# Transformer block with convolution, pooling, gating, attention and routed experts

A Trainium2 kernel in Tile, and a series of changes to it. Each change is traced through the code, then its result is given.

The kernel streams weight units in plan order by DMA into `units`, a pool of 18 slots, splits most of them into `hi` and `lo` parts on ScalarE and VectorE, and multiplies them on TensorE into eight PSUM banks. `take` and `take_unit` advance a step counter; `post` delays the emptying of banks by some steps, and `bg` and `bg2` hold generators that `pull` advances between matmuls. In the expert phase 16 pairs of experts are run: `gather` selects rows into `xs`, `gate_up`, `hidden` and `down` compute a pair into `gy`, `put_weights` builds `wsel`, and `put_back` adds the weighted rows to `x`. A guarded block, `with tc.If(n_left > 0):`, handles tokens that did not fit. Data are ordered by tracked tile dependencies and slot releases; `issue_after` adds only ordering on one engine.

## The inputs

The reference program's inputs, by name, type and shape:

~~~text
x: float32 [1, 256, 1024]
p: float32 [1, 1, 256, 256]
g_mix_pre: float32 [1, 1024]
w_in: float32 [1, 1024, 8192]
w_sgu_s: float32 [1, 8, 128, 128]
b_sgu_s: float32 [1, 8, 128]
g_sgu_v: float32 [1, 1024]
b_sgu_v: float32 [1, 1024]
w_sgu_out: float32 [1, 1024, 1024]
w_dw: float32 [1, 31, 1, 1024]
b_dw: float32 [1, 1024]
g_conv_ln: float32 [1, 1024]
b_conv_ln: float32 [1, 1024]
w_conv_out: float32 [1, 1024, 1024]
w_pool: float32 [1, 4, 256, 256]
s_pool: float32 [1, 1024]
w_pool_out: float32 [1, 1024, 1024]
w_out: float32 [1, 1024, 1024]
g_mix_post: float32 [1, 1024]
g_ffn_pre: float32 [1, 1024]
w_ffn_in: float32 [1, 1024, 5632]
w_ffn_out: float32 [1, 2816, 1024]
g_ffn_post: float32 [1, 1024]
w_ple: float32 [1, 256, 1024]
w_ple_gate: float32 [1, 1024, 1024]
c_2: float32 [1, 1024]
w_ada_2: float32 [1, 1024, 6144]
b_ada_2: float32 [1, 6144]
g_mix_2: float32 [1, 1024]
w_in_2: float32 [1, 1024, 3072]
g_dil_out_2: float32 [1, 512]
g_sb_out_2: float32 [1, 512]
w_out_2: float32 [1, 1024, 1024]
g_ffn_2: float32 [1, 1024]
w_group_2: float32 [1, 1024, 4]
w_expert_2: float32 [1, 1024, 32]
w_gate_2: float32 [1, 32, 1024, 512]
w_up_2: float32 [1, 32, 1024, 512]
w_down_2: float32 [1, 32, 512, 1024]
g_final_2: float32 [1024]
~~~

## The kernel

This version passes the check below. Parts that the changes do not touch are left out, as marked.

~~~python
import math
from contextlib import ExitStack, contextmanager, nullcontext
import numpy as np
import concourse.bass as bass
import concourse.tile as tile
from concourse import mybir
from concourse._compat import with_exitstack
F32 = mybir.dt.float32
F32R = mybir.dt.float32r
BF16 = mybir.dt.bfloat16
AF = mybir.ActivationFunctionType
OP = mybir.AluOpType
AX = mybir.AxisListType
PSUM = bass.MemoryType.PSUM
EPS = 1e-6
NE = 32
NCOL = 128 + 128 + 64 + 32 + 256 + 64 + 32
NATT = 384 + 128 + 2
def _plan():
    seq = []
    seq += [("pz", g) for g in (3, 2)]
    seq += [("conv", j) for j in range(8)]
# ... lines 23 to 64 left out
ROW = [MOE0 + 6 * s[1] + {"eg": 0, "eu": 2, "ed": 4}[s[0]] + s[2] if i >= MOE0 else i
       for i, s in enumerate(PLAN)]
def _cols(w, c0, n):
    k = w.shape[0] // 128
    return w[:, c0 * 128:(c0 + n) * 128].reshape(k, 128, n, 128).transpose(1, 2, 0, 3)
# ... lines 70 to 114 left out
def _vec(v):
    return np.asarray(v).reshape(-1, 128).T
VECS = ["g_mix_pre", "g_mix_post", "g_ffn_pre", "g_ffn_post", "b_dw", "g_conv_ln", "b_conv_ln",
        "s_pool", "g_sgu_v", "b_sgu_v", "g_mix_2", "g_dil_out_2", "g_sb_out_2", "g_ffn_2", "g_final_2", "b_ada_2"]
VOFF = {}
# ... lines 120 to 123 left out
NVEC = _o
NPAR = NVEC + 8 * 31
def _shape_constants():
# ... lines 127 to 144 left out
    first = np.broadcast_to(np.tile(8 * (32 * np.arange(32, dtype=f) + 1), 2)[None], (128, 64))
# ... lines 146 to 172 left out
def bc(ap, shape):
    return ap.to_broadcast(shape)
NS = 18
NH = 8
ASIDE = (2, 5)
@with_exitstack
def block_kernel(ctx: ExitStack, tc: tile.TileContext, A, out):
    nc = tc.nc
    P = 128
    V, S, G, T = nc.vector, nc.scalar, nc.gpsimd, nc.tensor
    last = {}
    def act(out, in_, func, **k):
        ins = S.activation(out, in_, func, **k).ins
        last["act" if func in (AF.Copy, AF.Identity, AF.Square, AF.Abs) else "func"] = ins
        return ins
    def table(func):
        with tc.issue_after(last["func"]):
            S.preload_act_table(func)
    @contextmanager
    def later(ins):
        with tc.issue_after(ins) if ins is not None else nullcontext():
            yield
    def mm(*a, **k):
        last["mm"] = T.matmul(*a, **k).ins
    consts = ctx.enter_context(tc.tile_pool(name="consts", bufs=1))
    units = ctx.enter_context(tc.tile_pool(name="units", bufs=NS))
    tmp = ctx.enter_context(tc.tile_pool(name="tmp", bufs=2))
    first = ctx.enter_context(ExitStack())
    halves = first.enter_context(tc.tile_pool(name="halves", bufs=NH))
    tpool = [first.enter_context(tc.tile_pool(name="wide", bufs=8))]
    psum = ctx.enter_context(tc.tile_pool(name="psum", bufs=8, space=PSUM))
    ctx.enter_context(tc.manual_schedule(engines={mybir.EngineType.SP}))
    live = [0]
    def unit(name, dt=F32):
        live[0] += 1
        assert live[0] <= NS, (name, live)
        return units.tile([P, 2048], dt, name=name, tag="u")
    def free(n=1):
        live[0] -= n
    def ps(name="ps"):
        return psum.tile([P, 512], F32, name=name, tag="ps")
    def t512(name, dt=F32):
        return tpool[0].tile([P, 512], dt, name=name, tag="t")
    def t256(name, dt=F32, shape=(P, 256)):
        return tmp.tile(list(shape), dt, name=name, tag="r", bufs=4)
    def k8(t):
        return t.rearrange("p (k t) -> p k t", k=8)
    def k2v(t):
        return t.rearrange("p (k t) -> p k t", k=2)
    def flat(ap):
        return ap.rearrange("p k t -> p (k t)")
    def over2(r):
        return bc(r[:, None, :], [P, 2, 256])
    st = {"order": 3, "hold": [], "dma": 0, "conv": 0, "use": 0, "cap": 4, "ahead": 2}
    raw, split = {}, {}
    NU = len(PLAN)
    def is_ada(h):
        return h < 2 * NU and PLAN[h // 2][0] == "ada"
    def whole(u):
        if u < MOE0:
            return PLAN[u][0] == "v" or PLAN[u][0] == "conv" and PLAN[u][1] in (2, 5)
        m = u - MOE0
        return m < NU - MOE0 - 4 and m % 16 == 9
    def prefetch(upto=-1):
        while st["dma"] < NU and ((len(raw) < st["cap"] and live[0] < NS) or st["dma"] <= upto):
            u = st["dma"]
            raw[u] = unit("raw")
            n = 2 if u == 0 else 1
            for i in range(n):
                c = slice(i * 2048 // n, (i + 1) * 2048 // n)
                nc.sync.dma_start(raw[u][:, c], A["ws"][ROW[u]][:, c])
            st["dma"] += 1
    cond = {}
    def convert():
        h = st["conv"]
        u, i = divmod(h, 2)
        prefetch(u)
        r = raw[u][:, i * 1024:(i + 1) * 1024]
        if is_ada(h):
            col = 2 * PLAN[u][1] + i
            V.scalar_tensor_tensor(r, r, 1.0, cond["c"], op0=OP.mult, op1=OP.mult,
                                   accum_out=mod[:, col:col + 1])
        elif whole(u):
            split[h] = (r,)
        else:
            lo = halves.tile([P, 1024], F32R, name="lo", tag="h")
            hi = halves.tile([P, 1024], F32R, name="hi", tag="h")
            after = st["hold"].pop(0) if st["hold"] else (None, None)
            with later(after[0]):
                act(hi, r, AF.Copy)
            with later(after[1]):
                st["lo"] = V.tensor_sub(lo, r, hi).ins
            split[h] = (hi, lo)
        if i and not whole(u):
            raw.pop(u)
            free()
        st["conv"] += 1
    def convert_unit(parts=1):
        u = st["mconv"]
        prefetch(u)
        if whole(u):
            split[u] = (raw[u],)
        else:
            hi, lo = unit("hi", F32R), unit("lo", F32R)
            for i in range(parts):
                c = slice(i * 2048 // parts, (i + 1) * 2048 // parts)
                after = st["hold"].pop(0) if st["hold"] else (None, None)
                with later(after[0]):
                    st["hi"] = act(hi[:, c], raw[u][:, c], AF.Copy)
                with later(after[1]):
                    st["lo"] = V.tensor_sub(lo[:, c], raw[u][:, c], hi[:, c]).ins
            split[u] = (hi, lo)
            raw.pop(u)
            free()
        st["mconv"] += 1
    def take_unit(*name):
        u = st["use"]
        assert PLAN[u] == tuple(name), (PLAN[u], name)
        st["use"] = u + 1
        prefetch()
        while st["mconv"] <= min(u + 2, NU - 1):
            convert_unit()
        prefetch()
        for i in range(2):
            st["step"] += 1
            settle()
            pull(st["bg"])
            if not i:
                yield split.pop(u)
        if whole(u):
            raw.pop(u)
            free()
        else:
            free(2)
    def take(*name):
        u = st["use"]
        while PLAN[u][0] == "ada":
            u += 1
        assert PLAN[u] == tuple(name), (PLAN[u], name)
        st["use"] = u + 1
        for h in (2 * u, 2 * u + 1):
            n, k = h, st["ahead"]
            while k and n < 2 * NU - 1:
                n += 1
                k -= not is_ada(n)
            prefetch()
            while st["conv"] <= min(n, 2 * MOE0 - 1):
                convert()
            prefetch()
            st["step"] += 1
            settle()
            pull(st["bg"])
            yield split.pop(h)
        if whole(u):
            raw.pop(u)
            free()
    due = []
    st["step"] = 0
    def post(fn, n=1):
        due.append((st["step"] + n, fn))
    def settle(all_=False):
        while due and (all_ or min(d[0] for d in due) <= st["step"]):
            i = min(range(len(due)), key=lambda i: due[i][0])
            fn = due.pop(i)[1]
            with behind():
                fn()
    @contextmanager
    def behind():
        on = st["order"] == 1
        with later(st["hi"] if on else None), later(st["lo"] if on else None):
            yield
    def flush():
        settle(True)
    bg, bg2 = [], []
    st["bg"] = 1
    def pull_from(q, n):
        while q and n > 0:
            try:
                next(q[0])
                n -= 1
            except StopIteration:
                q.pop(0)
    def pull(n=1):
        with later(st["lo"] if st["order"] & 1 else None), later(last["mm"] if st["order"] & 2 else None), behind():
            pull_from(bg, n)
            pull_from(bg2, 1)
    def drain():
        while bg or bg2:
            pull(1000)
    x = k8(unit("x"))
    par = consts.tile([P, NPAR], F32, name="par")
    nc.scalar.dma_start(par, A["par"])
    for k in range(0, 8, 2):
        nc.sync.dma_start(x[:, k:k + 2], A["xt"][:, k:k + 2])
    prefetch()
    cst = consts.tile([P, NCOL], F32, name="cst")
    nc.sync.dma_start(cst, A["cst"])
    wr = consts.tile([P, 8, 36], F32, name="wr")
    nc.sync.dma_start(wr, A["wr"])
    mod = consts.tile([P, 48], F32, name="mod")
    aux1, aux2 = unit("aux1"), unit("aux2")
    swT = aux1[:, :1024].rearrange("p (h i) -> p h i", h=8)
    cnt = aux1[:, 1024:]
    rowb = aux2[:, 1024:]
    def everywhere(dst, src):
        nc.scalar.dma_start(dst, bass.AP(tensor=src.tensor, offset=src.offset, ap=[[0, P], [1, 1024]]))
    nc.sync.dma_start(cnt, A["cnt"])
    def vec(name, k=None):
        o = VOFF[name]
        return par[:, o:o + 8] if k is None else par[:, o + k:o + k + 1]
# ... lines 383 to 389 left out
    ones = consts.tile([P, P], F32, name="ones")
    V.memset(ones, 1.0 / 1024)
    epst = consts.tile([P, 1], F32, name="epst")
    V.memset(epst, EPS)
    one1 = consts.tile([P, P], F32, name="one1")
    V.memset(one1, 1.0)
    def split_act(src, hi, lo):
        act(hi, src, AF.Copy)
        V.tensor_sub(lo, src, hi)
    def square_sum(acc, src, first, last, wait=0, added=1):
        sq = t512("sq")
        st["sq"] = act(sq, src, AF.Square)
        j = st["nsq"] = 0 if first else st["nsq"] + 1
        if 0 < j < added:
            st["sqadd"] = V.tensor_tensor(st["sqs"], st["sqs"], sq, op=OP.add).ins
        else:
            st["sqs"] = sq
        if j + 1 < added:
            return
        sq = st["sqs"]
        def add():
            for i in range(2):
                mm(acc[:, :256], ones, sq[:, i * 256:(i + 1) * 256], start=j == added - 1 and i == 0,
                   stop=last and i == 1)
        if wait:
            post(add, wait)
        else:
            add()
    def rstd_of(acc, mult=1.0):
        r = t256("rstd")
        act(r, acc[:, :256], AF.Sqrt, bias=epst, scale=mult)
        V.reciprocal(r, r)
        return r
    def fm(dst, w, t0, xh, xl, ks, start=True, stop=True):
        if len(w) == 1:
            for i, k in enumerate(ks):
                mm(dst, w[0][:, (t0 + i) * 128:(t0 + i + 1) * 128], rs[3][:, k], start=start and i == 0,
                   stop=stop and i == len(ks) - 1)
            return
        hi, lo = w
        n = len(ks)
        for i, k in enumerate(ks):
            c = slice((t0 + i) * 128, (t0 + i + 1) * 128)
            mm(dst, hi[:, c], xh[:, k], start=start and i == 0, stop=False)
            mm(dst, hi[:, c], xl[:, k], start=False, stop=False)
            mm(dst, lo[:, c], xh[:, k], start=False, stop=stop and i == n - 1)
    K8 = list(range(8))
    def fm2(name, xh, xl, *unit_name):
        p = ps(name)
        for m, w in enumerate(take(*unit_name)):
            fm(p[:, m * 256:(m + 1) * 256], w, 0, xh, xl, K8)
        return p
    def fmk(name, xh, xl, names):
        banks = [ps(name) for _ in names]
        ws = [list(take(*u)) for u in names]
        for k in K8:
            for p, w in zip(banks, ws):
                for m, (hi, lo) in enumerate(w):
                    d = p[:, m * 256:(m + 1) * 256]
                    c = slice(k * 128, (k + 1) * 128)
                    mm(d, hi[:, c], xh[:, k], start=k == 0 and m == 0, stop=False, skip_group_check=True)
                    mm(d, lo[:, c], xh[:, k], start=False, stop=False, skip_group_check=True)
                    mm(d, hi[:, c], xl[:, k], start=False, stop=k == 7, skip_group_check=True)
        return banks
    def tm(dst, xh, xl, k0, start, stop, *unit_name):
        for m, w in enumerate(take(*unit_name)):
            for i in range(2):
                k = k0 + 2 * m + i
                c = slice(i * 512, (i + 1) * 512)
                a, z = start and k == k0, stop and k == k0 + 3
                for tt in range(2):
                    t = slice(tt * 128, (tt + 1) * 128)
                    if len(w) == 1:
                        mm(dst[tt], rs[3][:, k, t], w[0][:, c], start=a, stop=z)
                        continue
                    hi, lo = w
                    mm(dst[tt], xh[:, k, t], hi[:, c], start=a, stop=False)
                    mm(dst[tt], xl[:, k, t], hi[:, c], start=False, stop=False)
                    mm(dst[tt], xh[:, k, t], lo[:, c], start=False, stop=z)
    def normed_part(xt, gname, rstd, k2, hi, lo, t):
        t = flat(t[:, 2 * k2:2 * k2 + 2])
        for i in range(2):
            k = 2 * k2 + i
            V.scalar_tensor_tensor(t[:, i * 256:(i + 1) * 256], xt[:, k], vec(gname, k), rstd,
                                   op0=OP.mult, op1=OP.mult)
        split_act(t, flat(hi[:, 2 * k2:2 * k2 + 2]), flat(lo[:, 2 * k2:2 * k2 + 2]))
    def scaled(xt, gname, ks, hi, lo):
        for k in ks:
            act(hi[:, k], xt[:, k], AF.Copy, scale=vec(gname, k))
            V.scalar_tensor_tensor(lo[:, k], xt[:, k], vec(gname, k), hi[:, k], op0=OP.mult, op1=OP.subtract)
    acc = ps("ss")
    xgh, xgl = k8(unit("xgh", F32R)), k8(unit("xgl", F32R))
    scaled(x, "g_mix_pre", K8, xgh, xgl)
    plh, pll = k8(unit("plh", F32R)), k8(unit("pll", F32R))
    rs = []
    def first_rstd():
        for k2 in range(4):
            square_sum(acc, flat(x[:, 2 * k2:2 * k2 + 2]), k2 == 0, k2 == 3)
        rs.append(rstd_of(acc))
        rs.extend((k8(unit("nh", F32R)), k8(unit("nl", F32R)), k8(unit("hn"))))
        for k2 in range(4):
            post(lambda k2=k2: normed_part(x, "g_mix_pre", rs[0], k2, *rs[1:]), k2 + 1)
    post(first_rstd, 1)
    def pool_in(g, xh, xl, r=None):
        p = fm2("pz", xh, xl, "pz", g)
        def window():
            zp = k2v(t512("zp"))
            if r is not None:
                V.tensor_tensor(zp, k2v(p), over2(r[0]), op=OP.mult)
            else:
                act(flat(zp), p, AF.Copy)
            src = zp
            for d in range(g + 1):
                sh = 1 << d
                dst = k2v(t512("zs"))
                G.tensor_tensor(dst[:, :, sh:], src[:, :, sh:], src[:, :, :256 - sh], op=OP.add)
                G.tensor_copy(dst[:, :, :sh], src[:, :, :sh])
                src = dst
            t = t512("pt")
            G.tensor_tensor(k2v(t), src, over2(cnt[:, g * 256:(g + 1) * 256]), op=OP.mult)
            G.tensor_tensor(k2v(t), k2v(t), zp, op=OP.subtract)
            post(lambda: split_act(t, flat(plh[:, 2 * g:2 * g + 2]), flat(pll[:, 2 * g:2 * g + 2])), 4)
        post(window, 3 if r is not None and not r else 1)
    for g in (3, 2):
        pool_in(g, xgh, xgl, rs)
    free(2)
    while len(rs) < 4:
        settle(True)
    hnh, hnl, _ = rs[1:]
    ch, ca = k8(unit("ch")), k8(unit("ca"))
    def w_dw(j, k):
        return par[:, NVEC + 31 * j + k:NVEC + 31 * j + k + 1]
    def taps_aside(j):
        act(ca[:, j], ch[:, j], AF.Identity, bias=vec("b_dw", j), scale=w_dw(j, 30))
        for d in range(1, 31):
            t = t256("tap")
            act(t[:, :256 - d], ch[:, j, :256 - d], AF.Copy, scale=w_dw(j, 30 - d))
            G.tensor_tensor(ca[:, j, d:], ca[:, j, d:], t[:, :256 - d], op=OP.add)
            if d % 2 == 0:
                yield
    def taps(j):
        def w(k):
            return w_dw(j, k)
# ... lines 533 to 538 left out
    def mean_of(acc, sums):
        for j, t in enumerate(sums):
            for i in range(2):
                mm(acc[:, :256], ones, t[:, i * 256:(i + 1) * 256], start=j + i == 0, stop=j + i == 2)
    def conv_tail():
        while bg2:
            pull_from(bg2, 1000)
        free()
        m = ps("cm")
        c2 = [t512("c2") for i in range(2)]
        for i in range(2):
            G.tensor_tensor(c2[i], flat(ca[:, 2 * i:2 * i + 2]), flat(ca[:, 2 * i + 4:2 * i + 6]), op=OP.add)
        for _ in range(4):
            yield
# ... lines 553 to 580 left out
        for j2 in range(4):
            k = slice(2 * j2, 2 * j2 + 2)
            split_act(flat(ca[:, k]), flat(hi[:, k]), flat(lo[:, k]))
            if j2 % 2:
                yield
        free()
    st["bg"] = 4
    for j in range(8):
        p = fm2("pc", hnh, hnl, "conv", j)
        def gated(j=j, p=p):
            sg = t256("sg")
            act(sg, p[:, 256:], AF.Sigmoid)
            V.tensor_mul(ch[:, j], p[:, :256], sg)
            (bg2 if j in ASIDE else bg).append((taps_aside if j in ASIDE else taps)(j))
        post(gated)
    post(lambda: bg.append(conv_tail()), 1)
    st["bg"] = 1
    for g in (1, 0):
        pool_in(g, hnh, hnl)
    nc.scalar.dma_start(swT, A["sguw"])
    everywhere(rowb, A["sgub"])
    everywhere(aux2[:, :1024], A["cvec"])
    G.memset(swT[64:128, :, 0:64], 0.0)
    st["cap"] = 3
    vt = unit("vt").rearrange("p (t n) -> p t n", t=2)
    bn = tmp.tile([P, 2, 2, 6], F32, name="bn", tag="bn", bufs=1)
    for n in range(2):
        pv = [ps("pv"), ps("pv")]
        for k in range(2):
            tm(pv, hnh, hnl, 4 * k, k == 0, k == 1, "v", n, k)
        def value(n=n, pv=pv):
            for tt in range(2):
                c = slice(n * 512, (n + 1) * 512)
                act(vt[:, tt, c], pv[tt], AF.Gelu_apprx_tanh)
                V.bn_stats(bn[:, tt, n], vt[:, tt, c])
        post(value)
    free()
    ag = tmp.tile([P, 2, 2], F32, name="ag", tag="ag", bufs=1)
    mx = k8(unit("mx"))
    def value_norm():
        for tt in range(2):
            V.bn_aggr(ag[:, tt], bn[:, tt].rearrange("p a b -> p (a b)"))
        act(ag[:, :, 1:2], ag[:, :, 1:2], AF.Sqrt, bias=epst)
        V.reciprocal(ag[:, :, 1:2], ag[:, :, 1:2])
        for tt in range(2):
            V.tensor_scalar(vt[:, tt], vt[:, tt], ag[:, tt, 0:1], ag[:, tt, 1:2], op0=OP.subtract, op1=OP.mult)
# ... lines 627 to 632 left out
        def keep():
            for i in range(2):
                h = 2 * h2 + i
                V.scalar_tensor_tensor(mx[:, h].rearrange("p (n t) -> p n t", n=2),
                                       p[:, i * 256:(i + 1) * 256].rearrange("p (n t) -> p n t", n=2),
                                       vec("g_sgu_v", h), bc(rowb[:, None, h * 128:(h + 1) * 128], [P, 2, 128]),
                                       op0=OP.mult, op1=OP.add)
        post(keep)
    def row_bias(n):
        p = ps("rw")
        mm(p, one1, flat(swT[:, 4 * n:4 * n + 4]), start=True, stop=True)
        def keep():
            for h in range(4):
                c = slice((4 * n + h) * 128, (4 * n + h + 1) * 128)
                V.scalar_tensor_tensor(rowb[:, c], p[:, h * 128:(h + 1) * 128], vec("b_sgu_v", 4 * n + h),
                                       rowb[:, c], op0=OP.mult, op1=OP.add)
        post(keep)
    for n in range(2):
        post(lambda n=n: row_bias(n), n + 1)
    post(value_norm, 2)
    for h2 in range(4):
# ... lines 654 to 660 left out
            def keep(g=g, p=p):
                for m in range(2):
                    k = 2 * g + m
                    act(pmh[:, k], p[:, m * 256:(m + 1) * 256], AF.Copy, scale=vec("s_pool", k))
                    V.scalar_tensor_tensor(pml[:, k], p[:, m * 256:(m + 1) * 256], vec("s_pool", k), pmh[:, k],
                                           op0=OP.mult, op1=OP.subtract)
            post(keep)
    mg = k8(unit("mg"))
    def gate(b, j, sg):
        p = fm2("pgt", hnh, hnl, "gate", b, j)
        post(lambda: act(sg, p, AF.Sigmoid))
    def branch(b, bh, bl, first=False, last=None):
        if last:
            gates = unit("gates")
# ... lines 675 to 709 left out
        def gated(j=j, p=p):
            t = t512("uv")
            act(t, p, AF.Gelu_apprx_tanh)
            V.tensor_mul(t, t, flat(mx[:, 2 * j:2 * j + 2]))
            split_act(t, flat(uvh[:, 2 * j:2 * j + 2]), flat(uvl[:, 2 * j:2 * j + 2]))
# ... lines 715 to 720 left out
    free(3)
    def post_norm(o, acc, gname, upper, lower, then=None):
        og = []
        r = rstd_of(acc)
# ... lines 725 to 734 left out
        def inorder(f, *a, **k):
            e = "act" if f is act else "dve"
            with later(before.get(e)):
                i = f(*a, **k)
                before[e] = i if f is act else i.ins
            return before[e]
# ... lines 741 to 757 left out
    for j in range(4):
        p = fm2("po", mgh, mgl, "wo", j)
        o4.append(p)
        post(lambda j=j, p=p: square_sum(acc, p, j == 0, j == 3, wait=1, added=3))
    free(2)
    pw = k8(unit("pw"))
# ... lines 764 to 777 left out
    def upper(k2, x2, inorder):
        for k in (2 * k2, 2 * k2 + 1):
            inorder(act, xh[:, k], x[:, k], AF.Copy, scale=vec("g_ffn_pre", k))
        inorder(act, flat(pw[:, 2 * k2:2 * k2 + 2]), pws[k2], AF.Copy)
        square_sum(acc2, x2, k2 == 0, k2 == 3)
    def lower(k2, inorder):
        for k in (2 * k2, 2 * k2 + 1):
            inorder(V.scalar_tensor_tensor, xl[:, k], x[:, k], vec("g_ffn_pre", k), xh[:, k],
                    op0=OP.mult, op1=OP.subtract)
# ... lines 787 to 799 left out
            def gate_f(p=p, sg=sg):
                V.tensor_tensor(k2v(sg), k2v(p), over2(r), op=OP.mult)
                act(sg, sg, AF.Silu)
            post(gate_f)
            p = fm2("pfu", xh, xl, "fu", j)
            def hidden_f(j=j, p=p, sg=sg):
                V.tensor_tensor(k2v(sg), k2v(sg), over2(r), op=OP.mult)
                V.tensor_mul(sg, p, sg)
                fh, fl = t512("fh", F32R), t512("fl", F32R)
                split_act(sg, fh, fl)
                fs[j] = (fh, fl)
# ... lines 811 to 829 left out
    def upper(k2, x2, inorder):
        last["upper"] = inorder(act, flat(xh[:, 2 * k2:2 * k2 + 2]), x2, AF.Copy)
    def lower(k2, inorder):
        c = slice(2 * k2, 2 * k2 + 2)
        ins = inorder(V.tensor_sub, flat(xl[:, c]), flat(x[:, c]), flat(xh[:, c]))
        if not k2:
            held.append((last["upper"], ins))
# ... lines 837 to 840 left out
    def ple(j, p):
        sg = t512("sg")
        act(sg, p, AF.Sigmoid)
        x2 = flat(x[:, 2 * j:2 * j + 2])
        V.tensor_mul(sg, sg, flat(pw[:, 2 * j:2 * j + 2]))
        V.tensor_add(x2, x2, sg)
        square_sum(acc, x2, j == 0, j == 3, wait=1)
# ... lines 848 to 889 left out
    gm = consts.tile([P, 2, 8], F32, name="gm")
# ... lines 891 to 906 left out
    def project(a):
        t = k8(unit("qk"))
        qk[a] = t
        for j in range(4):
            p = fm2("pq", hh, hl, "qk", a, j)
            post(lambda j=j, p=p: act(flat(t[:, 2 * j:2 * j + 2]), p, AF.Copy,
                                               scale=0.125 if j < 2 else 1.0))
    def project_v(a):
        pv = [ps("pv"), ps("pv")]
        for k in range(2):
            tm(pv, hh, hl, 4 * k, k == 0, k == 1, "v2", a, k)
        def keep():
            for tt in range(2):
                V.tensor_copy(vv[:, a, tt], pv[tt])
        post(keep)
    def head(t, h, part):
        r = slice((h % 2) * 64, (h % 2) * 64 + 64)
        return t[r, (0 if part == "q" else 4) + h // 2]
# ... lines 925 to 933 left out
    def wide(name):
        return unit(name).rearrange("p (h c) -> p h c", h=4)
# ... lines 936 to 966 left out
    B = ((0, slice(0, 128)), (1, slice(128, 384)))
    def dilated(hs):
        t = qk[0]
        mx = tmp.tile([P, 4, 2], F32, name="mx", tag="mx", bufs=2)
        den = tmp.tile([P, 4, 2], F32, name="den", tag="den", bufs=2)
# ... lines 972 to 1009 left out
    def go(g):
        for _ in g:
            return
    mxh, mxl = {}, {}
    def normed_heads(a, acc):
        r = rstd_of(acc, 2.0)
        for k2 in range(2):
            t = t512("nt")
            for i in range(2):
                k = 2 * k2 + i
                V.scalar_tensor_tensor(t[:, i * 256:(i + 1) * 256], o_all[:, 4 * a + k],
                                       vec("g_sb_out_2" if a else "g_dil_out_2", k), r,
                                       op0=OP.mult, op1=OP.mult)
            h, l = t512("mxh", F32R), t512("mxl", F32R)
            split_act(t, h, l)
            mxh[2 * a + k2], mxl[2 * a + k2] = k2v(h), k2v(l)
    def head_squares(a):
        acc = ps("ss")
        for k2 in range(2):
            square_sum(acc, flat(o_all[:, 4 * a + 2 * k2:4 * a + 2 * k2 + 2]), k2 == 0, k2 == 1)
        return acc
# ... lines 1031 to 1052 left out
    brow = consts.tile([P, 36], F32, name="brow")
    V.tensor_copy(brow, pb[:, :36])
    V.tensor_tensor(wr, wr, bc(gm[:, 1, :, None], [P, 8, 36]), op=OP.mult)
    gains = unit("dg")
    shift = gains[:, 1024:]
    gains = gains[:, :1024].rearrange("p (k f) -> p k f", k=8)
    for k in range(8):
        V.tensor_scalar(gains[:, k], ident, gm[:, 1, k:k + 1], None, op0=OP.mult)
    for k4 in range(2):
        p = ps("pb")
        for i in range(4):
# ... lines 1064 to 1066 left out
            mm(p[:, i * 128:(i + 1) * 128], one1, t, start=True, stop=True)
        act(shift[:, k4 * 512:(k4 + 1) * 512], p, AF.Copy)
    project_v(0)
    flush()
# ... lines 1071 to 1078 left out
    acc = head_squares(0)
    with tc.issue_after(last["func"]):
        normed_heads(0, acc)
    project_v(1)
    flush()
    go(s0)
    go(s1)
    normed_heads(1, head_squares(1))
    free(7)
    st["cap"] = 11
    po = [ps("po") for i in range(4)]
    for u in range(4):
        w2 = list(take("wo2", u))
        h, l = mxh[u], mxl[u]
        for m in range(8):
            d = po[m // 2][:, (m % 2) * 256:(m % 2 + 1) * 256]
            c = slice(m * 128, (m + 1) * 128)
            for k, (hi, lo) in enumerate(w2):
                mm(d, hi[:, c], h[:, k], start=(u == 0 and k == 0 and m % 2 == 0), stop=False, skip_group_check=True)
                mm(d, hi[:, c], l[:, k], start=False, stop=False, skip_group_check=True)
                mm(d, lo[:, c], h[:, k], start=False, stop=(u == 3 and k == 1), skip_group_check=True)
    first.close()
    moe = ctx.enter_context(ExitStack())
    pairs = moe.enter_context(tc.tile_pool(name="pairs", bufs=3, reuse_waits="tile"))
    tpool[0] = moe.enter_context(tc.tile_pool(name="wide2", bufs=5, reuse_waits="tile"))
    st["mconv"] = MOE0
    convert_unit(2)
    acc = ps("ss")
    plg = ps("plg")
    for j in range(4):
        for i in range(2):
            k = 2 * j + i
            V.scalar_tensor_tensor(x[:, k], po[j][:, i * 256:(i + 1) * 256], mod[:, 16 + k:17 + k], x[:, k],
                                   op0=OP.mult, op1=OP.add)
        square_sum(acc, flat(x[:, 2 * j:2 * j + 2]), j == 0, j == 3, added=4)
        for k in (2 * j, 2 * j + 1):
            mm(plg[:36, :256], wr[:, k], x[:, k], start=k == 0, stop=k == 7)
# ... lines 1116 to 1122 left out
    for tt in range(2):
# ... lines 1124 to 1127 left out
        mm(ptk[:, 128 + tt:129 + tt], std[:, t], ident[:1, :1], start=False, stop=True, skip_group_check=True)
    end = last["mm"]
    hth, htl = (unit(n, F32R).rearrange("p (t n) -> p t n", t=2) for n in ("hth", "htl"))
    rt = consts.tile([P, 600], F32, name="rt")
    col = [0]
    def rtile(*shape):
        c = col[0]
        col[0] += math.prod(shape)
        v = rt[:, c:col[0]]
        if len(shape) == 1:
            return v
        names = "abc"[:len(shape)]
# ... lines 1140 to 1190 left out
    def keep_rows():
        for k4, tt, p in rows:
            c = slice(k4 * 512, (k4 + 1) * 512)
            t = t512("row")
            V.scalar_tensor_tensor(t, p, rk[:, tt:tt + 1], shift[:, c], op0=OP.mult, op1=OP.add)
            split_act(t, hth[:, tt, c], htl[:, tt, c])
# ... lines 1197 to 1205 left out
    def weights():
        V.tensor_tensor(ge, lg[:, :, 0:4], bc(gv[:, :, None], [P, 2, 4]), op=OP.subtract)
        V.tensor_tensor(ge, ge, bc(rk[:, :, None], [P, 2, 4]), op=OP.mult)
        act(ge, ge, AF.Exp)
        V.tensor_tensor(ed, top[:, 1], top[:, 0], op=OP.subtract)
        V.tensor_tensor(ed, ed, rk, op=OP.mult)
        act(ed, ed, AF.Exp)
        V.tensor_tensor(ms, at, end_slot, op=OP.is_lt)
        V.tensor_tensor(jk, pick, bc(ms[:, None], [P, 2, 2, 32]), op=OP.mult)
        V.tensor_reduce(fit, jk, axis=AX.X, op=OP.add)
        V.tensor_reduce(gs, ge, axis=AX.X, op=OP.add)
        V.reciprocal(gs, gs)
        V.tensor_scalar(wt[:, 1], ed, 1.0, None, op0=OP.add)
        V.reciprocal(wt[:, 1], wt[:, 1])
        V.tensor_tensor(wt[:, 0], gs, wt[:, 1], op=OP.mult)
        V.tensor_tensor(wt[:, 1], wt[:, 0], ed, op=OP.mult)
        for q in range(1, 4):
            slg.append(rtile(2, 2))
            V.tensor_scalar(slg[q], sl, -256.0 * q, None, op0=OP.add)
    xg, wsel = {}, {}
    xs = [pairs.tile([P, 8, 2, 192], F32R, name="xs", tag=f"xs{i}", bufs=1) for i in range(2)]
    hsz = [pairs.tile([P, 4, 192], F32R, name="hsz", tag=f"hsz{i}", bufs=1) for i in range(2)]
# ... lines 1228 to 1232 left out
    def gather(g):
        if g % 2 == 0:
            oh = ohs[g // 2] = [pairs.tile([P, 256], F32R, name="oh", tag="oh", bufs=4) for tt in range(2)]
            for tt in range(2):
                t1 = t256("oh1")
                V.tensor_scalar(t1, slot, slg[g // 2][:, 0, tt:tt + 1], None, op0=OP.is_equal)
                last["oh"] = V.scalar_tensor_tensor(oh[tt], slot, slg[g // 2][:, 1, tt:tt + 1], t1,
                                                    op0=OP.is_equal, op1=OP.add).ins
            yield
            yield
        oh = [t[:, (g % 2) * 128:(g % 2 + 1) * 128] for t in ohs[g // 2]]
        for k2 in range(4):
            p = ps("pg")
            for kk in range(2):
                k = 2 * k2 + kk
                for i, h in enumerate((hth, htl)):
                    c = slice(kk * 256 + i * 128, kk * 256 + (i + 1) * 128)
                    for tt in range(2):
                        mm(p[:, c], h[:, tt, k * 128:(k + 1) * 128], oh[tt],
                           start=kk + i + tt == 0, stop=tt == 1, skip_group_check=True)
            def keep(k2=k2, p=p):
                pv = p.rearrange("p (k i a b r) -> p k i a b r", k=2, i=2, a=2, b=2)
                for kk in range(2):
                    o = xs[g % 2][:, 2 * k2 + kk].rearrange("p a (h i r) -> p a h i r", h=3, i=2)
                    last["xg"] = act(o[:, :, 0:3:2], pv[:, kk].rearrange("p i a b r -> p a b i r"), AF.Copy)
            post(keep, 2)
            yield
    def put_weights(g):
        gw = [t512("gw") for tt in range(2)]
        for tt in range(2):
            t = [t256("gw1") for i in range(2)]
            for i in range(2):
                V.tensor_scalar(t[i], slot, slg[g][:, i, tt:tt + 1], wt[:, i, tt:tt + 1],
                                op0=OP.is_equal, op1=OP.mult)
            g4 = gw[tt].rearrange("p (e i r) -> p e i r", e=8, i=2)
            t3 = [v.rearrange("p (e r) -> p e r", e=8) for v in t]
            for i in range(2):
                V.tensor_tensor(g4[:, :, i], t3[0], t3[1], op=OP.add)
            yield
            yield
        for _ in range(6):
            yield
        wsel[g] = pairs.tile([P, 1024], F32, name="ws", tag="ws", bufs=1).rearrange("p (q t) -> p q t", q=4)
        for q2 in range(2):
            p = ps("pw")
            for i in range(2):
                for tt in range(2):
                    q = 2 * q2 + i
                    T.transpose(p[:, i * 256 + tt * 128:i * 256 + (tt + 1) * 128],
                                gw[tt][:, q * 128:(q + 1) * 128], ident)
            post(lambda p=p, q2=q2: act(wsel[g][:, 2 * q2:2 * q2 + 2].rearrange("p q t -> p (q t)"), p,
                                                 AF.Copy), 2)
            yield
    gy = {}
    def rows_times(terms):
        def run(ws):
            for j, w in enumerate(ws):
                for dst, rows, k, a, z in terms:
                    mm(dst, rows if len(ws) > 1 else rows.bitcast(F32), w[:, k * 512:(k + 1) * 512],
                       start=a and j == 0, stop=z and j == len(ws) - 1, skip_group_check=True)
        return run
    pes, gyu = {}, {}
    def window(t, e):
        return t[:, (e % 2) * 64:(e % 2) * 64 + 128]
    def gate_up(e):
        x4 = xs[e // 4 % 2][:, :, e // 2 % 2]
        q, odd = e // 2, e % 2 == 1
        if not odd:
            pes[q] = [ps("pe"), ps("pe")]
        for i, nm in enumerate(("eg", "eu")):
            p = pes[q][i]
            for k2 in range(2):
                for ws in take_unit(nm, e, k2):
                    rows_times([(p, window(x4[:, 4 * k2 + k], e), k, not odd and k2 + k == 0, odd and k2 + k == 4)
                                for k in range(4)])(ws)
        if odd:
            if q % 2 == 0:
                g = unit("gy")
                gy[q], gy[q + 1] = g[:, :1024], g[:, 1024:]
            for i in range(2):
                post(lambda i=i, p=pes[q][i]: act(gy[q][:, i * 512:(i + 1) * 512], p, AF.Copy), i + 2)
# ... lines 1314 to 1322 left out
        def product():
            act(sg, p[:, 0:256], AF.Silu)
            V.tensor_mul(sg, p[:, 256:512], sg)
        def parts():
            act(ho[:, :, 0:3:2, 0], sv, AF.Copy)
            V.tensor_sub(ho[:, :, 0:3:2, 1], sv, ho[:, :, 0:3:2, 0])
# ... lines 1329 to 1332 left out
    def down(e, hs):
        odd = e % 2 == 1
        if not odd:
            pds[:] = [ps("pd"), ps("pd")]
        for k2 in range(2):
            for ws in take_unit("ed", e, k2):
                rows_times([(pds[n], window(hs[:, 2 * k2 + i], e), 2 * i + n, not odd and k2 + i == 0,
                             odd and k2 + i == 2) for i in range(2) for n in range(2)])(ws)
        if odd:
            y = gy[e // 2]
            def keep(pd=list(pds)):
                for n in range(2):
                    if n and e == NE - 1:
                        V.tensor_copy(y[:, n * 512:(n + 1) * 512], pd[n])
                    else:
                        act(y[:, n * 512:(n + 1) * 512], pd[n], AF.Copy)
            post(keep, 2)
    def put_back(qs, after=None):
        for f2 in range(4):
            p = ps("py")
            for i in range(2):
                f = 2 * f2 + i
                for n, q in enumerate(qs):
                    mm(p[:, i * 256:(i + 1) * 256], gy[q][:, f * 128:(f + 1) * 128],
                       wsel[q // 4][:, q % 4], start=n == 0, stop=n == len(qs) - 1)
            def add(f2=f2, p=p):
                for i in range(2):
                    f = 2 * f2 + i
                    V.scalar_tensor_tensor(x[:, f], p[:, i * 256:(i + 1) * 256], mod[:, 40 + f:41 + f], x[:, f],
                                           op0=OP.mult, op1=OP.add)
            if after:
                after(add)
            else:
                post(add, 3)
            yield
        for q in qs:
            gy.pop(q)
            if q % 2:
                free()
    st["hold"] = held
    st["cap"] = 6
    convert_unit(2)
    st["order"] = 1
    keep_rows()
    free()
    for _ in gather(0):
        pass
    flush()
    with tc.issue_after(last["oh"]):
        weights()
    for p in range(NE // 2 + 1):
        if p < NE // 2:
            gate_up(2 * p)
        if p:
            if p == NE // 2:
                flush()
            hs = hidden(p - 1)
            if p == NE // 2:
                flush()
        if p < NE // 2:
            gate_up(2 * p + 1)
            if p % 2 == 0 and p < NE // 2 - 2:
                bg.append(gather(p // 2 + 1))
            if p % 4 == 2:
                bg.append(put_weights(p // 4))
            if p % 2 == 1:
                drain()
        if p:
            for e in (2 * p - 2, 2 * p - 1):
                down(e, hs)
            if p % 4 == 0 and p < NE // 2:
                post(lambda p=p: bg.insert(0, put_back([p - 4, p - 3, p - 2, p - 1])), 3)
            elif p == NE // 2 - 1:
                post(lambda p=p: bg.insert(0, put_back([p - 3, p - 2, p - 1])), 3)
    flush()
    drain()
    flush()
    full = tmp.tile([P, 1], F32, name="full", tag="full", bufs=1)
    V.tensor_reduce(full, fit, axis=AX.XY, op=OP.add)
    pn = ps("pn")
    mm(pn[:1, :1], full, one1[:, 0:1], start=True, stop=True)
    left = tmp.tile([1, 1], mybir.dt.int32, name="left", tag="left", bufs=1)
    V.tensor_scalar(left, pn[:1, :1], -1.0, 512.0, op0=OP.mult, op1=OP.add)
    n_left = nc.values_load(left, min_val=0, max_val=512)
    with tc.If(n_left > 0):
        hx = k8(unit("hx"))
        for k2 in range(4):
            p = ps("pT")
            for i in range(2):
                for tt in range(2):
                    k = 2 * k2 + i
                    for h in (hth, htl):
                        mm(p[:, i * 256 + tt * 128:i * 256 + (tt + 1) * 128],
                           h[:, tt, k * 128:(k + 1) * 128].bitcast(F32), ident, start=i + tt == 0 and h is hth,
                           stop=h is htl, skip_group_check=True)
            act(flat(hx[:, 2 * k2:2 * k2 + 2]), p, AF.Copy)
        wo = tmp.tile([P, 2, 64], F32, name="wo", tag="r", bufs=4)
        V.tensor_scalar(fit, fit, -1.0, 1.0, op0=OP.mult, op1=OP.add)
# ... lines 1431 to 1434 left out
        woT = tmp.tile([32, 256], F32, name="woT", tag="r", bufs=4)
# ... lines 1436 to 1439 left out
        turn = tmp.tile([32, 1], F32, name="turn", tag="turn", bufs=1)
        G.iota(turn, pattern=[[0, 1]], base=0, channel_multiplier=1, allow_small_or_imprecise_dtypes=True)
        sel = tmp.tile([32, P], F32, name="sel", tag="sel", bufs=1)
        wb = tmp.tile([P, 256], F32, name="wb", tag="r", bufs=4)
        xm = k8(unit("xm"))
        with tc.For_i(0, NE, 1) as e:
            wu = [unit("wu") for i in range(6)]
            for i in range(6):
                nc.sync.dma_start(wu[i], A["ws"][bass.ds(MOE0 + 6 * e + i, 1)].rearrange("u p n -> p (u n)"))
            V.tensor_scalar(sel, bc(turn, [32, P]), 0.0, None, op0=OP.is_equal)
            V.tensor_scalar(turn, turn, -1.0, None, op0=OP.add)
# ... lines 1451 to 1488 left out
    zero = tmp.tile([P, 1], F32, name="zero", tag="full", bufs=1)
# ... lines 1490 to 1506 left out
def kernel(**inputs):
# ... lines 1508 to 1513 left out
    aps = {k[3:-5]: nc.dram_tensor(k, v.shape, _mybir.dt.from_np(v.dtype), kind="ExternalInput").ap()
           for k, v in arrays.items()}
    out = nc.dram_tensor("out_0_dram", (128, 8, 256), F32, kind="ExternalOutput").ap()
# ... lines 1517 to 1522 left out
~~~

## The check

Each version is built for the chip and then run in the instruction-level simulator with its race detector on. The run must end, and the outputs must be finite and agree with the reference within bounds. A version can fail by a data race (a PSUM bank conflict among them), a semaphore race, a deadlock, NaN or inf, wrong values, a read of memory that it has not written, or a refusal by the build. The simulator fills memory that was never written with NaN and refuses most reads of bytes that still belong to an earlier tile. Tile gives a tile its slot at its first write; tiles of one tag take their slots in the order in which the code first writes them, while other ready work may be reordered; a deadlock over slots is found when the kernel is built.

## Change 1, to the kernel above

~~~diff
--- before.py
+++ after.py
@@ -1272,7 +1272,9 @@
             yield
         for _ in range(6):
             yield
-        wsel[g] = pairs.tile([P, 1024], F32, name="ws", tag="ws", bufs=1).rearrange("p (q t) -> p q t", q=4)
+        if not g:
+            wsel["u"] = unit("ws").rearrange("p (g q t) -> p g q t", g=2, q=4)
+        wsel[g] = wsel["u"][:, g % 2]
         for q2 in range(2):
             p = ps("pw")
             for i in range(2):
@@ -1360,17 +1362,14 @@
                     f = 2 * f2 + i
                     V.scalar_tensor_tensor(x[:, f], p[:, i * 256:(i + 1) * 256], mod[:, 40 + f:41 + f], x[:, f],
                                            op0=OP.mult, op1=OP.add)
-            if after:
-                after(add)
-            else:
-                post(add, 3)
+            (after or post)(add)
             yield
         for q in qs:
             gy.pop(q)
             if q % 2:
                 free()
     st["hold"] = held
-    st["cap"] = 6
+    st["cap"] = 5
     convert_unit(2)
     st["order"] = 1
     keep_rows()
~~~

The change keeps the `wsel` groups in two halves of one unit `ws` instead of a `pairs` tile, posts `put_back`'s `add` one step later instead of three, and lowers `cap` to 5. Two things are to be checked: whether `live[0]` stays within `NS` with `ws` never freed, and whether each half of `wsel["u"]` is rewritten only after `put_back` has read its earlier group.

In the expert phase `x`, `hth` and `htl` hold three units and `ws` one. A `gy` unit serves two pairs; `gy[4]` opens a third at `p` = 4, and `put_back` of pairs 0 to 3 frees two by the `drain()` of `p` = 5. `take_unit` converts up to `u + 2`, so three units hold six of `hi` and `lo`. `raw` may start above the new `cap`, filled under the `cap` of 11, but it falls as units are used and holds at most 5 before `gy` opens its third unit. The sum is 3 + 1 + 3 + 6 + 5 = 18, which is `NS`; the lower `cap` pays for `ws`. After the loop `raw` and `split` are empty, which leaves room for `hx`, `xm` and six `wu`.

Groups 0 and 2 use half 0, groups 1 and 3 half 1. Group 2 is written only after its `put_weights` is appended at `p` = 10, while the 32 matmuls of group 0's `put_back` are traced by `p` = 5; for groups 3 and 1 the steps are 14 and 9. Both accesses name the same tile, so each rewrite waits for those reads. No group 4 exists, so `wsel[3]` stays valid. The earlier `add` still waits for its own bank.

Verdict: it passes the check.

Result: the version passed the check.

## Change 2, to the kernel above

~~~diff
--- before.py
+++ after.py
@@ -229,8 +229,6 @@
     def is_ada(h):
         return h < 2 * NU and PLAN[h // 2][0] == "ada"
     def whole(u):
-        if u < MOE0:
-            return PLAN[u][0] == "v" or PLAN[u][0] == "conv" and PLAN[u][1] in (2, 5)
         m = u - MOE0
         return m < NU - MOE0 - 4 and m % 16 == 9
     def prefetch(upto=-1):
@@ -252,8 +250,6 @@
             col = 2 * PLAN[u][1] + i
             V.scalar_tensor_tensor(r, r, 1.0, cond["c"], op0=OP.mult, op1=OP.mult,
                                    accum_out=mod[:, col:col + 1])
-        elif whole(u):
-            split[h] = (r,)
         else:
             lo = halves.tile([P, 1024], F32R, name="lo", tag="h")
             hi = halves.tile([P, 1024], F32R, name="hi", tag="h")
@@ -263,7 +259,7 @@
             with later(after[1]):
                 st["lo"] = V.tensor_sub(lo, r, hi).ins
             split[h] = (hi, lo)
-        if i and not whole(u):
+        if i:
             raw.pop(u)
             free()
         st["conv"] += 1
@@ -323,9 +319,6 @@
             settle()
             pull(st["bg"])
             yield split.pop(h)
-        if whole(u):
-            raw.pop(u)
-            free()
     due = []
     st["step"] = 0
     def post(fn, n=1):
@@ -421,11 +414,6 @@
         V.reciprocal(r, r)
         return r
     def fm(dst, w, t0, xh, xl, ks, start=True, stop=True):
-        if len(w) == 1:
-            for i, k in enumerate(ks):
-                mm(dst, w[0][:, (t0 + i) * 128:(t0 + i + 1) * 128], rs[3][:, k], start=start and i == 0,
-                   stop=stop and i == len(ks) - 1)
-            return
         hi, lo = w
         n = len(ks)
         for i, k in enumerate(ks):
@@ -452,27 +440,28 @@
                     mm(d, hi[:, c], xl[:, k], start=False, stop=k == 7, skip_group_check=True)
         return banks
     def tm(dst, xh, xl, k0, start, stop, *unit_name):
-        for m, w in enumerate(take(*unit_name)):
+        for m, (hi, lo) in enumerate(take(*unit_name)):
             for i in range(2):
                 k = k0 + 2 * m + i
                 c = slice(i * 512, (i + 1) * 512)
                 a, z = start and k == k0, stop and k == k0 + 3
                 for tt in range(2):
                     t = slice(tt * 128, (tt + 1) * 128)
-                    if len(w) == 1:
-                        mm(dst[tt], rs[3][:, k, t], w[0][:, c], start=a, stop=z)
-                        continue
-                    hi, lo = w
                     mm(dst[tt], xh[:, k, t], hi[:, c], start=a, stop=False)
                     mm(dst[tt], xl[:, k, t], hi[:, c], start=False, stop=False)
                     mm(dst[tt], xh[:, k, t], lo[:, c], start=False, stop=z)
-    def normed_part(xt, gname, rstd, k2, hi, lo, t):
-        t = flat(t[:, 2 * k2:2 * k2 + 2])
+    def normed_part(xt, gname, rstd, k2, hi, lo):
+        t = t512("nt")
         for i in range(2):
             k = 2 * k2 + i
             V.scalar_tensor_tensor(t[:, i * 256:(i + 1) * 256], xt[:, k], vec(gname, k), rstd,
                                    op0=OP.mult, op1=OP.mult)
         split_act(t, flat(hi[:, 2 * k2:2 * k2 + 2]), flat(lo[:, 2 * k2:2 * k2 + 2]))
+    def normed(xt, gname, rstd):
+        hi, lo = k8(unit("nh", F32R)), k8(unit("nl", F32R))
+        for k2 in range(4):
+            normed_part(xt, gname, rstd, k2, hi, lo)
+        return hi, lo
     def scaled(xt, gname, ks, hi, lo):
         for k in ks:
             act(hi[:, k], xt[:, k], AF.Copy, scale=vec(gname, k))
@@ -486,7 +475,7 @@
         for k2 in range(4):
             square_sum(acc, flat(x[:, 2 * k2:2 * k2 + 2]), k2 == 0, k2 == 3)
         rs.append(rstd_of(acc))
-        rs.extend((k8(unit("nh", F32R)), k8(unit("nl", F32R)), k8(unit("hn"))))
+        rs.extend((k8(unit("nh", F32R)), k8(unit("nl", F32R))))
         for k2 in range(4):
             post(lambda k2=k2: normed_part(x, "g_mix_pre", rs[0], k2, *rs[1:]), k2 + 1)
     post(first_rstd, 1)
@@ -513,9 +502,9 @@
     for g in (3, 2):
         pool_in(g, xgh, xgl, rs)
     free(2)
-    while len(rs) < 4:
+    while len(rs) < 3:
         settle(True)
-    hnh, hnl, _ = rs[1:]
+    hnh, hnl = rs[1:]
     ch, ca = k8(unit("ch")), k8(unit("ca"))
     def w_dw(j, k):
         return par[:, NVEC + 31 * j + k:NVEC + 31 * j + k + 1]
@@ -614,7 +603,6 @@
                 act(vt[:, tt, c], pv[tt], AF.Gelu_apprx_tanh)
                 V.bn_stats(bn[:, tt, n], vt[:, tt, c])
         post(value)
-    free()
     ag = tmp.tile([P, 2, 2], F32, name="ag", tag="ag", bufs=1)
     mx = k8(unit("mx"))
     def value_norm():
@@ -1100,7 +1088,7 @@
     first.close()
     moe = ctx.enter_context(ExitStack())
     pairs = moe.enter_context(tc.tile_pool(name="pairs", bufs=3, reuse_waits="tile"))
-    tpool[0] = moe.enter_context(tc.tile_pool(name="wide2", bufs=5, reuse_waits="tile"))
+    tpool[0] = moe.enter_context(tc.tile_pool(name="wide2", bufs=4, reuse_waits="tile"))
     st["mconv"] = MOE0
     convert_unit(2)
     acc = ps("ss")
@@ -1380,6 +1368,7 @@
     flush()
     with tc.issue_after(last["oh"]):
         weights()
+    post(lambda: bg.append(put_weights(0)), 16)
     for p in range(NE // 2 + 1):
         if p < NE // 2:
             gate_up(2 * p)
@@ -1393,8 +1382,8 @@
             gate_up(2 * p + 1)
             if p % 2 == 0 and p < NE // 2 - 2:
                 bg.append(gather(p // 2 + 1))
-            if p % 4 == 2:
-                bg.append(put_weights(p // 4))
+            if p % 4 == 2 and p // 4 < 3:
+                bg.append(put_weights(p // 4 + 1))
             if p % 2 == 1:
                 drain()
         if p:
@@ -1414,6 +1403,8 @@
     left = tmp.tile([1, 1], mybir.dt.int32, name="left", tag="left", bufs=1)
     V.tensor_scalar(left, pn[:1, :1], -1.0, 512.0, op0=OP.mult, op1=OP.add)
     n_left = nc.values_load(left, min_val=0, max_val=512)
+    moe.close()
+    tpool[0] = ctx.enter_context(tc.tile_pool(name="wide3", bufs=8))
     with tc.If(n_left > 0):
         hx = k8(unit("hx"))
         for k2 in range(4):
~~~

The change splits all early weights but the `ada` units, drops `hn`, cuts `wide2` to four buffers, runs `put_weights` earlier, and replaces `moe` by `wide3` before the `If`. Two things are to be checked: whether `wsel[g + 1]` can wait for `put_back` to release the single `ws` slot without a deadlock, and whether no tile of `pairs`, `wsel[3]` included, is read after `moe.close()`.

`put_weights(1)` is appended at `p` = 2 and emptied by the `drain()` of `p` = 3, while `put_back` of pairs 0 to 3 follows at `p` = 5. The copy into `wsel[1]` must wait for the one `ws` slot and keeps two of eight banks. `put_back` needs `gy`, `wsel[0]` and `py` banks, none of which waits for that copy; six banks keep turning and other ready work passes it. This place holds.

The loop posts `put_back` for pairs 0 to 11 in fours, then for 12, 13 and 14. Nothing from there to `moe.close()` puts back pair 15, whose eight matmuls read `wsel[3][:, 3]`. They are needed whatever `n_left` is, so they stand behind the `If`.

`units` (144 KiB), `pairs` (38), `wide2` (8), tag `r` (4) and `wide3` (16) exceed the roughly 208 KiB that the Trainium skill's page "SBUF — State Buffer" calls usable, so `wide3` takes over the closed pools' space. That handover waits for `ws`'s release, the release for pair 15's reads, those for the `If` in front of them, and the `If` for the handover. The circle is closed.

Verdict: it deadlocks.

Result: the version deadlocked.

~~~text
DeadlockException: Deadlock detected!
  line 1508, in kernel: with _tile.TileContext(nc, schedule_with_timeline_sim=True) as tc:
~~~

## Change 3, to the kernel above

~~~diff
--- before.py
+++ after.py
@@ -1380,6 +1380,7 @@
     flush()
     with tc.issue_after(last["oh"]):
         weights()
+    post(lambda: bg.append(put_weights(0)), 16)
     for p in range(NE // 2 + 1):
         if p < NE // 2:
             gate_up(2 * p)
@@ -1393,8 +1394,8 @@
             gate_up(2 * p + 1)
             if p % 2 == 0 and p < NE // 2 - 2:
                 bg.append(gather(p // 2 + 1))
-            if p % 4 == 2:
-                bg.append(put_weights(p // 4))
+            if p % 4 == 2 and p // 4 < 3:
+                bg.append(put_weights(p // 4 + 1))
             if p % 2 == 1:
                 drain()
         if p:
@@ -1414,6 +1415,8 @@
     left = tmp.tile([1, 1], mybir.dt.int32, name="left", tag="left", bufs=1)
     V.tensor_scalar(left, pn[:1, :1], -1.0, 512.0, op0=OP.mult, op1=OP.add)
     n_left = nc.values_load(left, min_val=0, max_val=512)
+    moe.close()
+    tpool[0] = ctx.enter_context(tc.tile_pool(name="wide3", bufs=8))
     with tc.If(n_left > 0):
         hx = k8(unit("hx"))
         for k2 in range(4):
~~~

The change starts `put_weights(0)` by a post, issues each later group one round of four pairs earlier, and closes `moe` for a new pool `wide3` before the `If`. Two things are to be checked: whether every read of `wsel[3]`, pair 15's included, precedes `moe.close()`, and whether `wsel[g + 1]` can wait for the one `ws` slot until `put_back` has read `wsel[g]`, without a deadlock.

`put_back` is posted at `p` = 4, 8 and 12 for four pairs each and at `p` = 15 for pairs 12, 13 and 14; at `p` = 16 both conditions are false. Every line from the loop to `moe.close()` is printed, and none puts back pair 15. Its eight matmuls, which read `wsel[3][:, 3]`, are needed whatever `n_left` is, so they stand behind the `If`.

`units` takes 144 KiB, `pairs` 38, `wide2` 10 and `wide3` 16. With `consts` and `tmp` this passes the roughly 208 KiB usable by the Trainium skill's page "SBUF — State Buffer", so `wide3` lies in space that `moe` gives up. The handover, in front of the `If`, needs `ws` released; `ws`, with one slot and none free, needs pair 15's reads; these need the `If` to be past; the `If` needs the handover. No step can be first.

The second place is harmless: the copy into `wsel[1]` waits with two of eight banks held, and the `put_back` that reads `wsel[0]` depends on nothing behind that copy.

Verdict: it deadlocks.

Result: the version deadlocked.

~~~text
DeadlockException: Deadlock detected!
  line 1520, in kernel: with _tile.TileContext(nc, schedule_with_timeline_sim=True) as tc:
~~~

## Change 4, on top of change 1

~~~diff
--- before.py
+++ after.py
@@ -229,8 +229,6 @@
     def is_ada(h):
         return h < 2 * NU and PLAN[h // 2][0] == "ada"
     def whole(u):
-        if u < MOE0:
-            return PLAN[u][0] == "v" or PLAN[u][0] == "conv" and PLAN[u][1] in (2, 5)
         m = u - MOE0
         return m < NU - MOE0 - 4 and m % 16 == 9
     def prefetch(upto=-1):
@@ -252,8 +250,6 @@
             col = 2 * PLAN[u][1] + i
             V.scalar_tensor_tensor(r, r, 1.0, cond["c"], op0=OP.mult, op1=OP.mult,
                                    accum_out=mod[:, col:col + 1])
-        elif whole(u):
-            split[h] = (r,)
         else:
             lo = halves.tile([P, 1024], F32R, name="lo", tag="h")
             hi = halves.tile([P, 1024], F32R, name="hi", tag="h")
@@ -263,7 +259,7 @@
             with later(after[1]):
                 st["lo"] = V.tensor_sub(lo, r, hi).ins
             split[h] = (hi, lo)
-        if i and not whole(u):
+        if i:
             raw.pop(u)
             free()
         st["conv"] += 1
@@ -278,7 +274,7 @@
                 c = slice(i * 2048 // parts, (i + 1) * 2048 // parts)
                 after = st["hold"].pop(0) if st["hold"] else (None, None)
                 with later(after[0]):
-                    st["hi"] = act(hi[:, c], raw[u][:, c], AF.Copy)
+                    act(hi[:, c], raw[u][:, c], AF.Copy)
                 with later(after[1]):
                     st["lo"] = V.tensor_sub(lo[:, c], raw[u][:, c], hi[:, c]).ins
             split[u] = (hi, lo)
@@ -323,9 +319,6 @@
             settle()
             pull(st["bg"])
             yield split.pop(h)
-        if whole(u):
-            raw.pop(u)
-            free()
     due = []
     st["step"] = 0
     def post(fn, n=1):
@@ -333,14 +326,7 @@
     def settle(all_=False):
         while due and (all_ or min(d[0] for d in due) <= st["step"]):
             i = min(range(len(due)), key=lambda i: due[i][0])
-            fn = due.pop(i)[1]
-            with behind():
-                fn()
-    @contextmanager
-    def behind():
-        on = st["order"] == 1
-        with later(st["hi"] if on else None), later(st["lo"] if on else None):
-            yield
+            due.pop(i)[1]()
     def flush():
         settle(True)
     bg, bg2 = [], []
@@ -353,7 +339,7 @@
             except StopIteration:
                 q.pop(0)
     def pull(n=1):
-        with later(st["lo"] if st["order"] & 1 else None), later(last["mm"] if st["order"] & 2 else None), behind():
+        with later(st["lo"] if st["order"] & 1 else None), later(last["mm"] if st["order"] & 2 else None):
             pull_from(bg, n)
             pull_from(bg2, 1)
     def drain():
@@ -421,11 +407,6 @@
         V.reciprocal(r, r)
         return r
     def fm(dst, w, t0, xh, xl, ks, start=True, stop=True):
-        if len(w) == 1:
-            for i, k in enumerate(ks):
-                mm(dst, w[0][:, (t0 + i) * 128:(t0 + i + 1) * 128], rs[3][:, k], start=start and i == 0,
-                   stop=stop and i == len(ks) - 1)
-            return
         hi, lo = w
         n = len(ks)
         for i, k in enumerate(ks):
@@ -452,27 +433,28 @@
                     mm(d, hi[:, c], xl[:, k], start=False, stop=k == 7, skip_group_check=True)
         return banks
     def tm(dst, xh, xl, k0, start, stop, *unit_name):
-        for m, w in enumerate(take(*unit_name)):
+        for m, (hi, lo) in enumerate(take(*unit_name)):
             for i in range(2):
                 k = k0 + 2 * m + i
                 c = slice(i * 512, (i + 1) * 512)
                 a, z = start and k == k0, stop and k == k0 + 3
                 for tt in range(2):
                     t = slice(tt * 128, (tt + 1) * 128)
-                    if len(w) == 1:
-                        mm(dst[tt], rs[3][:, k, t], w[0][:, c], start=a, stop=z)
-                        continue
-                    hi, lo = w
                     mm(dst[tt], xh[:, k, t], hi[:, c], start=a, stop=False)
                     mm(dst[tt], xl[:, k, t], hi[:, c], start=False, stop=False)
                     mm(dst[tt], xh[:, k, t], lo[:, c], start=False, stop=z)
-    def normed_part(xt, gname, rstd, k2, hi, lo, t):
-        t = flat(t[:, 2 * k2:2 * k2 + 2])
+    def normed_part(xt, gname, rstd, k2, hi, lo):
+        t = t512("nt")
         for i in range(2):
             k = 2 * k2 + i
             V.scalar_tensor_tensor(t[:, i * 256:(i + 1) * 256], xt[:, k], vec(gname, k), rstd,
                                    op0=OP.mult, op1=OP.mult)
         split_act(t, flat(hi[:, 2 * k2:2 * k2 + 2]), flat(lo[:, 2 * k2:2 * k2 + 2]))
+    def normed(xt, gname, rstd):
+        hi, lo = k8(unit("nh", F32R)), k8(unit("nl", F32R))
+        for k2 in range(4):
+            normed_part(xt, gname, rstd, k2, hi, lo)
+        return hi, lo
     def scaled(xt, gname, ks, hi, lo):
         for k in ks:
             act(hi[:, k], xt[:, k], AF.Copy, scale=vec(gname, k))
@@ -486,7 +468,7 @@
         for k2 in range(4):
             square_sum(acc, flat(x[:, 2 * k2:2 * k2 + 2]), k2 == 0, k2 == 3)
         rs.append(rstd_of(acc))
-        rs.extend((k8(unit("nh", F32R)), k8(unit("nl", F32R)), k8(unit("hn"))))
+        rs.extend((k8(unit("nh", F32R)), k8(unit("nl", F32R))))
         for k2 in range(4):
             post(lambda k2=k2: normed_part(x, "g_mix_pre", rs[0], k2, *rs[1:]), k2 + 1)
     post(first_rstd, 1)
@@ -513,9 +495,9 @@
     for g in (3, 2):
         pool_in(g, xgh, xgl, rs)
     free(2)
-    while len(rs) < 4:
+    while len(rs) < 3:
         settle(True)
-    hnh, hnl, _ = rs[1:]
+    hnh, hnl = rs[1:]
     ch, ca = k8(unit("ch")), k8(unit("ca"))
     def w_dw(j, k):
         return par[:, NVEC + 31 * j + k:NVEC + 31 * j + k + 1]
@@ -614,7 +596,6 @@
                 act(vt[:, tt, c], pv[tt], AF.Gelu_apprx_tanh)
                 V.bn_stats(bn[:, tt, n], vt[:, tt, c])
         post(value)
-    free()
     ag = tmp.tile([P, 2, 2], F32, name="ag", tag="ag", bufs=1)
     mx = k8(unit("mx"))
     def value_norm():
@@ -1085,7 +1066,7 @@
     go(s1)
     normed_heads(1, head_squares(1))
     free(7)
-    st["cap"] = 11
+    st["cap"] = 10
     po = [ps("po") for i in range(4)]
     for u in range(4):
         w2 = list(take("wo2", u))
@@ -1100,7 +1081,7 @@
     first.close()
     moe = ctx.enter_context(ExitStack())
     pairs = moe.enter_context(tc.tile_pool(name="pairs", bufs=3, reuse_waits="tile"))
-    tpool[0] = moe.enter_context(tc.tile_pool(name="wide2", bufs=5, reuse_waits="tile"))
+    tpool[0] = moe.enter_context(tc.tile_pool(name="wide2", bufs=4, reuse_waits="tile"))
     st["mconv"] = MOE0
     convert_unit(2)
     acc = ps("ss")
~~~

The change splits every early weight but the `ada` units into `hi` and `lo`, drops `hn` and `behind()`, lowers the `cap` of 11 to 10 and cuts `wide2` to four buffers. Two things are to be checked: whether four `wide2` slots serve the expert phase without a cycle when `behind()` orders nothing, and whether `live[0]` matches the units in use after the `hn` allocation and the `free()` calls are removed.

`put_weights` is appended at `p` = 2, 6, 10 and 14 and emptied by the `drain()` of the next odd `p`. Its two `gw` tiles are given up by their transposes, so groups never overlap and two of four slots stay free. Each `row` tile ends with its own `split_act`, and of the four `sq` tiles three end with their add into `st["sqs"]`. The `row` slots and those three `sq` slots are thus released by work that asks for no later `t` tile; the first `sq` tile is held through the adds, which leaves three of the four slots for the other three. `pull` keeps only the edge to `st["lo"]`, an instruction already traced, and conversions use `u` slots alone, so no circle arises.

`hn` was one `unit` call, and the `free()` after the `"v"` loop was its return; both go, and `while len(rs) < 3` matches the three entries left. The early weights that were kept whole now go to `halves`, which `live` does not count, and `if i:` frees each `raw` unit once, in place of the deleted `free()` in `take`. `whole` would misjudge a negative `m`, but only `convert_unit` and `take_unit` still call it, with `u` from `MOE0` on. The count therefore matches.

Verdict: it passes the check.

Result: the version passed the check.

## Change 5, on top of change 4

~~~diff
--- before.py
+++ after.py
@@ -274,7 +274,7 @@
                 c = slice(i * 2048 // parts, (i + 1) * 2048 // parts)
                 after = st["hold"].pop(0) if st["hold"] else (None, None)
                 with later(after[0]):
-                    act(hi[:, c], raw[u][:, c], AF.Copy)
+                    st["hi"] = act(hi[:, c], raw[u][:, c], AF.Copy)
                 with later(after[1]):
                     st["lo"] = V.tensor_sub(lo[:, c], raw[u][:, c], hi[:, c]).ins
             split[u] = (hi, lo)
@@ -326,7 +326,14 @@
     def settle(all_=False):
         while due and (all_ or min(d[0] for d in due) <= st["step"]):
             i = min(range(len(due)), key=lambda i: due[i][0])
-            due.pop(i)[1]()
+            fn = due.pop(i)[1]
+            with behind():
+                fn()
+    @contextmanager
+    def behind():
+        on = st["order"] == 1
+        with later(st["hi"] if on else None), later(st["lo"] if on else None):
+            yield
     def flush():
         settle(True)
     bg, bg2 = [], []
@@ -339,7 +346,7 @@
             except StopIteration:
                 q.pop(0)
     def pull(n=1):
-        with later(st["lo"] if st["order"] & 1 else None), later(last["mm"] if st["order"] & 2 else None):
+        with later(st["lo"] if st["order"] & 1 else None), later(last["mm"] if st["order"] & 2 else None), behind():
             pull_from(bg, n)
             pull_from(bg2, 1)
     def drain():
@@ -1066,7 +1073,7 @@
     go(s1)
     normed_heads(1, head_squares(1))
     free(7)
-    st["cap"] = 10
+    st["cap"] = 11
     po = [ps("po") for i in range(4)]
     for u in range(4):
         w2 = list(take("wo2", u))
@@ -1253,9 +1260,7 @@
             yield
         for _ in range(6):
             yield
-        if not g:
-            wsel["u"] = unit("ws").rearrange("p (g q t) -> p g q t", g=2, q=4)
-        wsel[g] = wsel["u"][:, g % 2]
+        wsel[g] = pairs.tile([P, 1024], F32, name="ws", tag="ws", bufs=1).rearrange("p (q t) -> p q t", q=4)
         for q2 in range(2):
             p = ps("pw")
             for i in range(2):
@@ -1343,14 +1348,17 @@
                     f = 2 * f2 + i
                     V.scalar_tensor_tensor(x[:, f], p[:, i * 256:(i + 1) * 256], mod[:, 40 + f:41 + f], x[:, f],
                                            op0=OP.mult, op1=OP.add)
-            (after or post)(add)
+            if after:
+                after(add)
+            else:
+                post(add, 3)
             yield
         for q in qs:
             gy.pop(q)
             if q % 2:
                 free()
     st["hold"] = held
-    st["cap"] = 5
+    st["cap"] = 6
     convert_unit(2)
     st["order"] = 1
     keep_rows()
@@ -1394,6 +1402,8 @@
     left = tmp.tile([1, 1], mybir.dt.int32, name="left", tag="left", bufs=1)
     V.tensor_scalar(left, pn[:1, :1], -1.0, 512.0, op0=OP.mult, op1=OP.add)
     n_left = nc.values_load(left, min_val=0, max_val=512)
+    moe.close()
+    tpool[0] = ctx.enter_context(tc.tile_pool(name="wide3", bufs=8))
     with tc.If(n_left > 0):
         hx = k8(unit("hx"))
         for k2 in range(4):
~~~

The change restores `behind()`, the single-buffer `ws` tile in `pairs`, the three-step `post` and the caps 11 and 6, and closes `moe` for `wide3` before the `If`. Two things are to be checked: whether four `wide2` slots suffice without a cycle under `behind()`'s edges, and whether every `put_back` that reads `wsel[3]`, pair 15's included, comes before `moe.close()`.

`put_weights` takes two `gw` tiles per group, given up by their transposes before the next group starts, so two of four `wide2` slots remain; each `row` tile ends with its own `split_act`. The edges of `behind()` lead back to `st["hi"]` and `st["lo"]`, conversions already traced. These ask only for `u` slots, which `live[0] <= NS` keeps within 18, so they wait only for earlier work and for no later `t` tile. This place holds.

The loop posts `put_back` for pairs 0 to 11 and for 12, 13 and 14. The printed lines from there to `moe.close()` hold no call for pair 15. Its eight reads of `wsel[3][:, 3]`, needed whatever `n_left` is, stand behind the `If`, and `wsel[3]` is now a `pairs` tile.

`units` 144 KiB, `pairs` 38, `wide2` 8, tag `r` 4 and `wide3` 16 exceed the roughly 208 KiB usable by the Trainium skill's page "SBUF — State Buffer", so `wide3` needs the closed pools' space. That handover waits for the single `ws` slot, `ws` for pair 15's reads, these for the `If`, and the `If` for the handover.

Verdict: it deadlocks.

Result: the version deadlocked.

~~~text
DeadlockException: Deadlock detected!
  line 1507, in kernel: with _tile.TileContext(nc, schedule_with_timeline_sim=True) as tc:
~~~
